# A change to a kernel

A Trainium2 kernel in raw Bass. Each change is traced through the code before it is run; then its result is given, and at the end why.

## The inputs

From the reference program:

~~~python
D_MODEL = 1024
BATCH = 1
SEQ = 512
DEPTH = 2
DEC_BATCH = 8
DEC_SEQ = 8
PAST_LEN = 2048
PAGE_SIZE = 128
D_MIX = D_MODEL
RET_HEADS = 4
RET_DK = D_MIX // 2 // RET_HEADS
RET_DV = RET_DK
RET_WIDTH = RET_HEADS * RET_DV
RET_CHUNK = 128
MLA_HEADS = 4
MLA_NOPE = 128
MLA_ROPE = 64
MLA_DV = (D_MIX - RET_WIDTH) // MLA_HEADS
MLA_WIDTH = MLA_HEADS * MLA_DV
Q_RANK = 384
KV_RANK = 256
MLA_SCALE = (MLA_NOPE + MLA_ROPE) ** -0.5
ATTN_BLOCK = 128
ROPE_BASE = 10000.0
EPS = 1e-6
GN_EPS = 1e-5
NEG_INF = -1e30
IN_COLS = 2 * RET_HEADS * RET_DK + 2 * RET_WIDTH + Q_RANK + KV_RANK + MLA_ROPE + MLA_WIDTH
kernel_name = "hymba_retention_mla_decode_step"
_drawn_inputs = setup_inputs
def setup_inputs(seed: int = 0) -> dict:
    key = jax.random.key(seed)
    ks = jax.random.split(key, 24)
    f32 = jnp.float32
    n_pages = PAST_LEN // PAGE_SIZE
    n_used = DEC_BATCH * n_pages
    n_pool = n_used + n_used // 4
    def nrm(k, shape, scale):
        return jax.random.normal(k, shape, f32) * scale
    def gain(k, n):
        return 1.0 + 0.02 * jax.random.normal(k, (DEPTH, n), f32)
    page_table = jax.random.permutation(ks[0], n_pool)[:n_used].reshape(DEC_BATCH, n_pages).astype(jnp.int32)
    return {
        "x_prompt": nrm(ks[1], (BATCH, SEQ, D_MODEL), 1.0),
        "x_sample": nrm(ks[2], (DEC_BATCH, DEC_SEQ, D_MODEL), 1.0),
        "cache_ckv": nrm(ks[3], (DEPTH, n_pool, PAGE_SIZE, KV_RANK), 1.0),
        "cache_kpe": nrm(ks[4], (DEPTH, n_pool, PAGE_SIZE, MLA_ROPE), 1.0),
        "state_ret": nrm(ks[5], (DEPTH, DEC_BATCH, RET_HEADS, RET_DK, RET_DV), 0.5),
        "page_table": page_table,
        "norm_w": gain(ks[6], D_MODEL),
        "w_in": nrm(ks[7], (DEPTH, D_MODEL, IN_COLS), D_MODEL ** -0.5),
        "q_a_norm_w": gain(ks[8], Q_RANK),
        "w_qb": nrm(ks[9], (DEPTH, Q_RANK, MLA_HEADS * (MLA_NOPE + MLA_ROPE)), Q_RANK ** -0.5),
        "qn_w": gain(ks[10], MLA_NOPE),
        "qp_w": gain(ks[11], MLA_ROPE),
        "kv_a_norm_w": gain(ks[12], KV_RANK),
        "kp_w": gain(ks[13], MLA_ROPE),
        "w_kb": nrm(ks[14], (DEPTH, KV_RANK, MLA_HEADS * MLA_NOPE), KV_RANK ** -0.5),
        "kn_w": gain(ks[15], MLA_NOPE),
        "w_vb": nrm(ks[16], (DEPTH, KV_RANK, MLA_HEADS * MLA_DV), KV_RANK ** -0.5),
        "ret_gn_w": gain(ks[17], RET_WIDTH),
        "w_out": nrm(ks[18], (DEPTH, D_MIX, D_MODEL), D_MIX ** -0.5),
    }
def setup_inputs(seed=0):
    import zlib
    import numpy as np
    out = dict(_drawn_inputs(seed))
    spreads = {}
    factors = {'cache_ckv': 2.788,
     'cache_kpe': 5.388,
     'q_a_norm_w': 8.0,
     'qn_w': 8.0,
     'qp_w': 8.0,
     'kv_a_norm_w': 2.865,
     'kp_w': 2.754,
     'kn_w': 8.0,
     'ret_gn_w': 4.887}
    for name, (base, spread) in spreads.items():
        noise = np.random.default_rng([zlib.crc32(name.encode()), seed]).standard_normal(out[name].shape)
        drawn = base * np.exp(spread * noise) if base else spread * noise
        out[name] = __import__('jax').numpy.asarray(drawn.astype(out[name].dtype))
    for name, factor in factors.items():
        out[name] = (out[name] * factor).astype(out[name].dtype)
    return out
~~~

## The kernel

This version passes the check below. Parts that the changes do not touch are left out, as marked.

~~~python
import numpy as np
import concourse.bass as bass
from concourse import mybir
from concourse.alu_op_type import AluOpType as ALU
FP32 = mybir.dt.float32
FP32R = mybir.dt.float32r
INT32 = mybir.dt.int32
ACT = mybir.ActivationFunctionType
AX = mybir.AxisListType
P = 128
DEPTH, D, SEQ = 2, 1024, 512
NB, NT = 8, 8
PAGE, NPAGE, POOL = 128, 16, 160
# ... lines 14 to 20 left out
KC = KVR // P
# ... lines 22 to 34 left out
PAIRS = NPAGE // 2
# ... lines 36 to 39 left out
HQ = H * NT
# ... lines 41 to 84 left out
def build(nc, x_prompt, x_sample, cache_ckv, cache_kpe, state_ret, page_table, norm_w, w_in, q_a_norm_w,
# ... lines 86 to 148 left out
    mx = place("mx", [P, 16, 4], FP32, at)
    at[0] = max(at[0], W_HI1 - 4 * DC * GW)
    kpe = place("kpe", [P, TILES, ROPE], FP32, at)
    GATE_AT = at[0]
    gate = place("gate", [P, 2, HW], FP32, at)
    kpe_t = nc.alloc_sbuf_tensor_at("kpe_t", [P, 2, TILES, ROPE], FP32, offset=GATE_AT)
    assert at[0] <= W_HI1
    gate_r = nc.alloc_sbuf_tensor_at("gate_r", [P, 2, HW], FP32, offset=NORM_AT)
    qsq = place("qsq", [P, H, DK + ROPE], FP32, at)
    ksq_p = place("ksq_p", [P, H, DK], FP32, at)
    qn = place("qn", [P, H, DK], FP32, at)
    qp = place("qp", [P, 3, H, ROPE], FP32, at)
    qkT = place("qkT", [P, 2 * H, P], FP32, at)
    S_AT = at[0]
    S = place("S", [P, H, DK], FP32, at)
    assert W_HI1 <= S_AT and at[0] <= W_HI1 + 4 * DC * (OG[1] - OG[0])
    on = place("on", [P, HW], FP32, at)
    read = nc.alloc_sbuf_tensor_at("read", [P, 2, HW], FP32, offset=S_AT)
    kn = place("kn", [P, H, DK], FP32, at)
    vm = place("vm", [P, GROUPS, DK], FP32, at)
    bn = nc.alloc_sbuf_tensor_at("bn", [P, H, 6], FP32, offset=NORM_AT)
    mv = nc.alloc_sbuf_tensor_at("mv", [P, H, 2], FP32, offset=NORM_AT + 96)
    prT = place("prT", [P, 2, SEQ], FP32, at)
    M_END = at[0]
    def rope_t(t):
        a, b = (0, 1) if t % 2 == 0 else (2, 3)
        n = rows(t)
        return [z[0:n, i, COLS - 2 * HW:COLS].rearrange("p (h a k) -> p h a k", h=2 * H, a=2) for i in (a, b)]
    END = nc.sbuf_usable_end // 64 * 64
    S0_AT = END - 4 * H * NB * DK
    KP_AT = S0_AT - 4 * NPAGE * ROPE
    assert M_END <= KP_AT, (M_END, KP_AT)
    wkbT = nc.alloc_sbuf_tensor_at("wkbT", [P, H, KVR], FP32, offset=KP_AT)
    S0 = nc.alloc_sbuf_tensor_at("S0", [P, H, NB, DK], FP32, offset=S0_AT)
    at = [D0]
    assert NPAGE * KVR <= H * NB * DK
    ckv = [nc.alloc_sbuf_tensor_at("ckv0", [P, NPAGE, KVR], FP32, offset=S0_AT),
           place("ckv1", [P, NPAGE, KVR], FP32, at)]
    kp = [nc.alloc_sbuf_tensor_at("kp0", [P, NPAGE, ROPE], FP32, offset=KP_AT),
          place("kp1", [P, NPAGE, ROPE], FP32, at)]
    cT_hi = place("cT_hi", [P, 2, 2 * KC, P], FP32R, at)
    cT_lo = place("cT_lo", [P, 2, 2 * KC, P], FP32R, at)
    ksq = place("ksq", [P, 2, 2, HQ + HW], FP32, at)
    kss = place("kss", [P, 2, HALF, H], FP32, at)
    kss_t = place("kss_t", [P, 2, 2, H], FP32, at)
    krs = place("krs", [P, 2, HALF, H], FP32, at)
    nope = place("nope", [P, 2, NPAGE, HQ], FP32, at)
    rot = place("rot", [P, 2, NPAGE, HQ], FP32, at)
    Pr = place("Pr", [P, 2, KT, HQ], FP32, at)
    m1 = place("m1", [P, P], FP32, at)
    m2 = place("m2", [HQ, 1], FP32, at)
    mdiag = place("mdiag", [P, HQ], FP32, at)
    den = place("den", [P, GROUPS, HQ], FP32, at)
    rden = place("rden", [P, 1], FP32, at)
    on_s = place("on_s", [P, KVR], FP32, at)
    N0 = OG[1] - OG[0]
    at[0] = max(at[0], W_HI1)
    wout0 = place("wout0", [P, 4, 2, N0], FP32, at)
    assert at[0] <= W_HI1 + 4 * DC * GW, (at[0], W_HI1)
    kpT = place("kpT", [P, 2, P], FP32, at)
    Ssc = place("Ssc", [P, 2, KT, HQ], FP32, at)
    Tn = place("Tn", [P, HALF, HQ], FP32, at)
    assert at[0] <= KP_AT, (at[0], KP_AT)
    out_s = z[0:ST, S_TILE, C_V:C_V + OG[1] - OG[0]]
    ps = nc.alloc_psum_tensor("ps", [P, 8, 512], FP32)
    layer_sems = []
    def sem(name, per_layer=True):
        s = nc.alloc_semaphore(name)
        if per_layer:
# ... lines 218 to 223 stand in the diff
    engines = ("tensor", "scalar", "vector", "gpsimd")
    arrived = {n: sem("arrived_" + n, False) for n in engines}
    go = {n: sem("go_" + n, False) for n in engines}
    const_in, pages_in = sem("const_in", False), sem("pages_in", False)
    x_in = [sem(f"x_in{t}", False) for t in range(TILES)]
    norm_in, wsmall_in, xold_in, s0_in, wout0_in = (sem(n) for n in
        ("norm_w_in", "wsmall_in", "xold_in", "s0_in", "wout0_in"))
    raw_in = [sem(f"raw_in{k}") for k in range(4)]
    page_in = [sem(f"page_in{k}") for k in range(2 * QUARTERS)]
    stage = sem("stage_done")
    out_done, state_out, x_out = sem("out_done"), sem("state_out"), sem("x_out", False)
    cleared = sem("cleared", False)
    x_sq, x_rs, x_normed, x_turned, x_hi, x_lo = (sem(n) for n in
        ("x_squared", "x_inv_root", "x_normed", "x_turned", "x_hi_kept", "x_lo_kept"))
    w_hi_ok, w_lo_ok, z_in_psum, z_kept = (sem(n) for n in
        ("w_hi_ready", "w_lo_ready", "z_in_psum", "z_kept"))
    pads_ok = sem("pads_zero")
    lat_sq, lat_rs, lat_ok, gr_tanh, gr_ok, gate_tanh, gate_ok = (sem(n) for n in
        ("latents_squared", "latents_inv_root", "latents_ready", "ret_gates_tanh", "ret_gates_ready",
         "gates_tanh", "gates_ready"))
    lat_turned, lat_kept, q_ps, q_sq, q_ss, qn_rs, qp_rs, qp_scaled, qp_ok, q_ok, q_turned, qp_turned, q_kept, qp_kept = (sem(n) for n in
        ("latents_turned", "latents_kept", "q_in_psum", "q_squared", "q_summed", "qn_inv_root", "qp_inv_root",
         "qp_scaled", "qp_ready", "qn_ready", "qn_turned", "qp_turned", "qn_kept", "qp_kept"))
    v_ps, k_ps, k_sq, k_ss, k_rs, k_ok, k_turned, k_kept, v_kept = (sem(n) for n in
        ("v_in_psum", "k_in_psum", "k_squared", "k_summed", "k_inv_root", "k_normed", "k_turned", "k_kept", "v_kept"))
    wkbT_ps, wkbT_kept, absorb_ps, absorb_kept, snew_ps, wkb_hi_ok, qkn_ok = (sem(n) for n in
        ("wkbT_in_psum", "wkbT_kept", "absorbed_in_psum", "absorbed_kept", "new_scores_in_psum",
         "wkb_hi_ready", "qkn_ready"))
    rope2, rope_mix, roped, r_turned, r_kept, a_ps, a_ok, o_ps, kvs_ps, s_ok, r_mean, r_rs, r_norm, y_ret = (
        sem(n) for n in
        ("rope_sin", "rope_mixed", "ret_roped", "ret_turned", "ret_turned_kept", "ret_scores_in_psum",
         "ret_scores_masked", "ret_out_in_psum", "ret_update_in_psum", "ret_state_ready",
         "ret_stats_ready", "ret_inv_root", "ret_out_normed", "ret_y_ready"))
    qs_ps, qs_kept, vm_ok, up_ps, up_ok, up_scaled = (sem(n) for n in
        ("step_read_in_psum", "step_read_kept", "step_v_masked", "step_update_in_psum",
         "step_state_added", "step_state_scaled"))
    sc_ps, sc_max, p_ok, pT_ps, pT_kept, po_ps, po_ok = (sem(n) for n in
        ("attn_scores_in_psum", "attn_max_ready", "attn_probs_ready", "attn_probs_turned",
         "attn_probs_kept", "attn_out_in_psum", "attn_y_ready"))
    c_turned, c_hi_ok, c_lo_ok, kp_turned, kpT_ok, kk_ps, kk_sq, kk_kept, kk_ss, kk_rs = (sem(n) for n in
        ("page_latents_turned", "page_hi_kept", "page_lo_kept", "page_kpe_turned", "page_kpe_kept",
         "page_keys_in_psum", "page_keys_squared", "page_scores_kept", "page_keys_summed", "page_inv_root"))
    qs_ok, rp_ps, rp_kept, ds_ok, m1_ok, m1_turned, m2_ok, mb_ps, sh_ok, pr_ok = (sem(n) for n in
        ("sequence_queries_beside_w", "rotary_scores_in_psum", "rotary_scores_kept", "half_scores_ready",
         "max_over_tiles", "max_turned", "max_diagonal", "max_spread", "scores_shifted", "probs_ready"))
    den_ok, den_ps, pv_ps, pv_all, on_ok, ot_ps, pv_ok = (sem(n) for n in
        ("denominators_summed", "denominators_turned", "latents_attended_a_quarter", "latents_attended", "latents_divided",
         "attended_turned", "attended_kept"))
    dy_ps, dy_ok = sem("decode_v_in_psum"), sem("decode_y_ready")
    z_s_moved, out_s_moved = sem("z_sample_lo_moved"), sem("out_sample_lo_moved")
    y_ready, y_turned, y_hi, y_lo, out_ps, x_new = (sem(n) for n in
        ("y_ready", "y_turned", "y_hi_kept", "y_lo_kept", "out_in_psum", "x_new_ready"))
    late_sems = [stage, out_done, norm_in, wsmall_in, xold_in, wout0_in, w_hi_ok, w_lo_ok,
                 y_ready, y_turned, y_hi, y_lo, out_ps, x_new, out_s_moved] + raw_in
    OUTS = 8
    X_OUTS = 6
    SMALL = 10
    def stage_end(eng, k):
        eng.drain()
        eng.sem_inc(stage, 1)
        eng.wait_ge(stage, len(engines) * (k + 1))
    def layer_end(eng, name):
        eng.drain()
        eng.sem_inc(arrived[name], 1)
        eng.wait_ge(go[name], 1)
        eng.sem_clear(go[name])
    block_cm = nc.Block()
    block = block_cm.__enter__()
# ... lines 292 to 294 left out
    def _(sp):
# ... lines 296 to 335 left out
        with sp.Fori(0, DEPTH) as L:
# ... lines 337 to 360 left out
            def load_page(seq, b, n):
                v = sp.value_load(pages[0:1, seq * NPAGE + n:seq * NPAGE + n + 1] if isinstance(seq, int)
                                  else pages[0:1, bass.ds(seq * NPAGE + n, 1)], min_val=0, max_val=POOL - 1)
# ... lines 364 to 366 left out
            def load_seq(seq, b, wait, quarters=range(QUARTERS)):
                for k in quarters:
                    numbers = [load_page(seq, b, k * QPAGES + n) for n in range(QPAGES)]
# ... lines 370 to 435 left out
    def _(pe):
        def product(out, lhs, rhs, first, last):
            (a_hi, a_lo), (b_hi, b_lo) = lhs, rhs
            pe.matmul(out, a_hi, b_hi, start=first, stop=False)
            pe.matmul(out, a_hi, b_lo, start=False, stop=False)
            return pe.matmul(out, a_lo, b_hi, start=False, stop=last)
# ... lines 442 to 467 left out
        with pe.Fori(0, DEPTH) as L:
            def tile_product(g, par, t, first):
                if first:
# ... lines 471 to 473 left out
                tile_products(ps[:, t, 0:GW], t, lambda c: w_hi[:, par, c, :], lambda c: w_lo[:, par, c, :])\
                    .then_inc(z_in_psum, 1)
            def group(g, par, first):
                pe.wait_ge(w_lo_ok, g * 4 + 4)
                for t in range(TILES):
                    tile_product(g, par, t, first)
# ... lines 480 to 712 left out
            turn_probs(3)
            scores(4)
            ret_out(1)
            attend(3)
            k_project(2)
            turn_probs(4)
            latents(3)
            scores(5)
            attend(4)
            q_turn(2)
            q_project(3)
            turn_probs(5)
            scores(6)
            k_turn(2)
            ret_turn(2)
            attend(5)
            qp_turn(2)
            ret_scores(2)
            scores(7)
            turn_probs(6)
            v_project(3)
            ret_out(2)
            attend(6)
            k_project(3)
            turn_probs(7)
            latents(S_TILE)
            scores(8)
            attend(7)
            q_project(S_TILE)
            turn_probs(8)
            scores(9)
            ret_turn(3)
            attend(8)
            q_turn(3)
            k_turn(3)
            ret_scores(3)
            scores(10)
            turn_probs(9)
            ret_out(3)
            attend(9)
            qp_turn(3)
            turn_probs(10)
            scores(11)
            attend(10)
            k_project(S_TILE)
            scores(12)
            turn_probs(11)
            ret_turn(S_TILE)
            attend(11)
            q_turn(S_TILE)
            qp_turn(S_TILE)
            scores(13)
            turn_probs(12)
            absorb()
            ret_scores(S_TILE)
            turn_probs(13)
            attend(12)
            ret_out(S_TILE)
            scores(14)
            attend(13)
            new_scores()
            scores(15)
            turn_probs(14)
            attend(14)
            turn_probs(15)
            attend(15)
            stage_end(pe, 1)
            CUT = (HQ + HW) // 2
            def turn_pair(n, b, q, use, first):
# ... lines 782 to 794 stand in the diff
            def pair_keys(n, seq, b, q, first, tiles):
                par = q % 2
                if q == 0:
                    pe.wait_ge(qs_ok, seq + 1)
                pe.wait_ge(c_lo_ok, n + 1)
                for j in tiles:
                    if not (first and q == 0):
                        pe.wait_ge(kk_kept, n * 2 + (j - 1))
                    for c in range(KC):
                        a = (cT_hi[:, par, 2 * j + c, :], cT_lo[:, par, 2 * j + c, :])
                        for k, (x, w) in enumerate(((a[0], wq_hi), (a[0], wq_lo), (a[1], wq_hi))):
                            for side in range(2):
                                w0 = b * HQ + side * CUT
# ... lines 808 to 819 stand in the diff
            def tail_max_turn(s):
                pe.wait_ge(m1_ok, s + 1)
                pe.transpose(ps[:, 7, O_MT:O_MT + P], m1[:, :], ident).then_inc(m1_turned, 1)
            def tail_max_spread(s):
                pe.wait_ge(m2_ok, s + 1)
                pe.matmul(ps[:, 7, O_MB:O_MB + HQ], ones, mdiag[:, :], start=True, stop=True)\
                    .then_inc(mb_ps, 1)
            def tail_attend(s, b):
                pe.wait_ge(pr_ok, s + 1)
                for n in range(KT):
                    g = n % GROUPS
                    rhs = c_new[:, :] if n == NPAGE else ckv[b][:, n, :]
                    m = pe.matmul(ps[g * HQ:(g + 1) * HQ, 7, O_PV:O_PV + KVR], Pr[:, b, n, :], rhs,
                                  start=n < GROUPS, stop=n + GROUPS >= KT)
                    if n % QPAGES == QPAGES - 1:
                        m.then_inc(pv_ps, 1)
                m.then_inc(pv_all, 1)
            def tail_den(s):
                pe.wait_ge(den_ok, s + 1)
                pe.matmul(ps[:, 7, O_DEN:O_DEN + 1], den[:, :, :].rearrange("p g c -> p (g c)"), ones[:, 0:1],
                          start=True, stop=True)\
                    .then_inc(den_ps, 1)
            def tail_turn(s):
                pe.wait_ge(on_ok, s + 1)
                for c in range(KC):
                    o = P + HQ + KVR + 16 + c * HQ
                    m = pe.matmul(ps[:, 7, o:o + HQ], on_s[:, c * P:(c + 1) * P], fold, start=True, stop=True)
                m.then_inc(ot_ps, 1)
            def sequence(seq, b, use, next_use, first, last):
# ... lines 849 to 862 stand in the diff
                        if q == 4:
                            tail_attend(seq - 1, 1 - b)
                        if q == 5:
                            tail_den(seq - 1)
                        if q == 6:
                            tail_turn(seq - 1)
            turn_pair(0, 0, 0, 1, True)
            sequence(0, 0, 1, 1, True, False)
            with pe.Fori(1, NB // 2) as i:
                sequence(i * 2 - 1, 1, i, i + 1, False, False)
                sequence(i * 2, 0, i + 1, i + 1, False, False)
            sequence(NB - 1, 1, NB // 2, None, False, True)
            tail_max_turn(NB - 1)
            tail_max_spread(NB - 1)
            tail_attend(NB - 1, 1)
            tail_den(NB - 1)
            tail_turn(NB - 1)
            pe.wait_ge(pv_ok, NB)
            for h in range(H):
                for c in range(KC):
                    m = pe.matmul(ps[0:ST, 0, h * DK:(h + 1) * DK], olat[:, c, h, :], wvb[:, c, h * DK:(h + 1) * DK],
                                  start=c == 0, stop=c == KC - 1)
            m.then_inc(dy_ps, 1)
            stage_end(pe, 2)
            def out_product(g, t):
                n_cols = OG[g + 1] - OG[g]
                if t == 0:
                    pe.wait_ge(w_lo_ok, 4 * NG + 4 * (g + 1))
                if g:
                    pe.wait_ge(x_new, TILES * (g - 1) + t + 1)
                else:
                    pe.wait_ge(y_lo, 2 * (t + 1))
                tile_products(ps[:, t, 0:n_cols], t, lambda c: w_hi[:, g % 2, c, 0:n_cols],
                              lambda c: w_lo[:, g % 2, c, 0:n_cols]).then_inc(out_ps, 1)
            first_group(lambda t: turn_tile(t, lambda t, c: zc(t, (C_GR if c < 4 else C_GA) + (c % 4) * P, P),
                                            y_ready, y_turned, y_lo),
                        lambda t: out_product(0, t))
            for g in range(1, 3):
                for t in range(TILES):
                    out_product(g, t)
            layer_end(pe, "tensor")
    @block.scalar
    def _(act):
        def keep_hi(t, turned, kept, scale):
            n = rows(t)
            for half in range(2):
                u = 2 * t + half
                act.wait_ge(turned, u + 1)
                cs = slice(4 * half, 4 * half + 4)
                act.activation(hT_s[:, cs, 0:ST] if t == S_TILE else hT_hi[:, cs, t * P:t * P + n],
                               ps[:, 5 + u % 3, :].rearrange("p (c n) -> p c n", c=4)[:, :, 0:n],
                               ACT.Copy, scale=scale).then_inc(kept, 1)
        act.wait_ge(const_in, 16)
        act.wait_ge(cleared, 1)
        with act.Fori(0, DEPTH) as L:
            def square_x(t):
                act.wait_ge(x_in[t], 16)
                act.activation(zc(t, D, D), zc(t, 0, D), ACT.Square, accum_out=stat[0:rows(t), t:t + 1])
                act.drain()
                act.sem_inc(x_sq, 1)
            def split(g, par, first):
                for k in range(4):
                    if k == 0 and not first:
                        act.wait_ge(z_in_psum, (g - 1) * TILES)
                    act.wait_ge(raw_in[k], 16 * (g + 1))
                    act.activation(w_hi[:, par, 2 * k:2 * k + 2, :], raw[:, k, :, :], ACT.Copy).then_inc(w_hi_ok, 1)
            def move_z(g):
                act.wait_ge(z_in_psum, TILES * g + TILES)
                dst = z[0:ST, S_TILE, g * GW:(g + 1) * GW] if isinstance(g, int) else z[0:ST, S_TILE, bass.ds(g * GW, GW)]
                act.activation(dst, ps[ST:P, S_TILE, 0:GW], ACT.Copy).then_inc(z_s_moved, 1)
# ... lines 933 to 942 left out
            def split_keys():
                act.wait_ge(wsmall_in, 16 * SMALL)
                act.activation(wq_hi[:, :, HQ:HQ + HW], wkb[:, :, :], ACT.Copy).then_inc(wkb_hi_ok, 1)
# ... lines 946 to 967 left out
            def keep_wkbT():
                act.wait_ge(wkbT_ps, 1)
                act.activation(wkbT[:, :, :].rearrange("p h (c k) -> p (h c k)", c=KC),
                               ps[:, 6:8, :].rearrange("p b n -> p (b n)"), ACT.Copy).then_inc(wkbT_kept, 1)
# ... lines 972 to 976 left out
            def keep_latents(t):
# ... lines 978 to 982 left out
                act.activation(cT[:, t % 2, :, 0:n],
                               ps[:, 0, 0:KC * P].rearrange("p (c n) -> p c n", c=KC)[:, :, 0:n],
                               ACT.Copy).then_inc(lat_kept, 1)
                act.activation(qlT[:, t % 2, :, 0:n],
                               ps[:, 1, 0:QC * P].rearrange("p (c n) -> p c n", c=QC)[:, :, 0:n],
                               ACT.Copy).then_inc(lat_kept, 1)
                act.activation(kpeT[0:ROPE, t * P:t * P + n], ps[0:ROPE, 0, KC * P:KC * P + n], ACT.Copy)\
                    .then_inc(lat_kept, 1)
            def keep_v(t):
                act.wait_ge(v_ps, t + 1)
                act.activation(V[:, t, :], ps[:, 2, :], ACT.Copy).then_inc(v_kept, 1)
# ... lines 994 to 1007 left out
            def keep_k(t):
                act.wait_ge(k_turned, t + 1)
                act.activation(knT[:, :, t * P:(t + 1) * P],
                               ps[:, 2, :].rearrange("p (h n) -> p h n", h=H), ACT.Copy).then_inc(k_kept, 1)
            def keep_q(t):
# ... lines 1013 to 1016 left out
                act.activation(qnT[:, t % 2, :, 0:n],
                               ps[:, 5, :].rearrange("p (h n) -> p h n", h=H)[:, :, 0:n],
                               ACT.Copy, scale=qkn_w[:, 0:1]).then_inc(q_kept, 1)
            def keep_qp(t):
# ... lines 1021 to 1023 left out
                if t == S_TILE:
                    act.wait_ge(pads_ok, 1)
                    for half in range(2):
                        m = act.activation(qp_s[half * ROPE:(half + 1) * ROPE, :, half, :, :].rearrange("p b h q -> p h b q"),
                                           src.rearrange("p h (b q) -> p h b q", b=NB), ACT.Copy)
                    m.then_inc(qp_kept, 1)
                else:
                    if t >= 2:
                        act.wait_ge(sc_ps, H * (t - 1))
                    act.activation(qpT[0:ROPE, t % 2, :, 0:n], src, ACT.Copy).then_inc(qp_kept, 1)
            def keep_absorbed():
                act.wait_ge(absorb_ps, 1)
                for c in range(KC):
                    act.activation(qt32[:, c, :, :, :].rearrange("p b h q -> p h b q"),
                                   ps[:, 2, c * H * ST:(c + 1) * H * ST].rearrange("p (h b q) -> p h b q", h=H, b=NB),
                                   ACT.Copy).then_inc(absorb_kept, 1)
                act.drain()
                act.activation(qt_hi[:, :, :, :, :].rearrange("p c b h q -> p (c b h q)"),
                               qt32[:, :, :, :, :].rearrange("p c b h q -> p (c b h q)"), ACT.Copy)\
                    .then_inc(absorb_kept, 1)
            def ret_keep(k):
# ... lines 1045 to 1048 left out
                act.activation(qkT[:, :, 0:n], ps[:, 6:8, :].rearrange("p b (h n) -> p (b h) n", h=H)[:, :, 0:n],
                               ACT.Copy).then_inc(r_kept, 1)
            def keep_read():
                act.wait_ge(qs_ps, 1)
                act.activation(read[:, :, :], ps[:, 6:8, :], ACT.Copy).then_inc(qs_kept, 1)
            def step_scale(h):
                act.wait_ge(up_ok, h + 1)
                act.activation(S0[:, h, :, :], S0[:, h, :, :], ACT.Copy, scale=float(np.exp(NT * np.float64(LOG_G[h]))))\
# ... lines 1057 to 1064 left out
            def keep_probs(n):
# ... lines 1066 to 1069 left out
                act.activation(prT[:, n % 2, 0:(i + 1) * P], ps[:, 5, 0:(i + 1) * P], ACT.Copy).then_inc(pT_kept, 1)
# ... lines 1071 to 1086 left out
            square_q(1)
            keep_qp(0)
            step_scale(0)
            keep_v(1)
            probs(0)
            probs(1)
            square_k(1)
            keep_probs(0)
            step_scale(1)
            keep_probs(1)
            keep_latents(2)
            step_scale(2)
            keep_q(1)
            step_scale(3)
            probs(2)
            square_q(2)
            keep_k(1)
            ret_keep(1)
            keep_probs(2)
            keep_qp(1)
            probs(3)
            keep_v(2)
            keep_probs(3)
            probs(4)
            square_k(2)
            keep_probs(4)
            keep_latents(3)
            keep_q(2)
            probs(5)
            square_q(3)
            keep_probs(5)
            keep_k(2)
            ret_keep(2)
            probs(6)
            keep_qp(2)
            keep_probs(6)
            keep_v(3)
            probs(7)
            square_k(3)
            keep_probs(7)
            keep_latents(S_TILE)
            probs(8)
            square_q(S_TILE)
            keep_probs(8)
            ret_keep(3)
            probs(9)
            keep_q(3)
            keep_k(3)
            keep_probs(9)
            probs(10)
            keep_qp(3)
            keep_probs(10)
            square_k(S_TILE)
            probs(11)
            keep_probs(11)
            probs(12)
            ret_keep(S_TILE)
            keep_q(S_TILE)
            keep_qp(S_TILE)
            keep_probs(12)
            probs(13)
            keep_absorbed()
            keep_probs(13)
            probs(14)
            keep_probs(14)
            probs(15)
            keep_probs(15)
            stage_end(act, 1)
            def keep_pair(n, q, first):
# ... lines 1156 to 1163 stand in the diff
            def square_pair(n, seq, b, q, first):
                CUT = (HQ + HW) // 2
# ... lines 1166 to 1179 stand in the diff
            def sequence(seq, b, first, last):
                for q in range(PAIRS):
                    n = seq * PAIRS + q
                    if q + 1 < PAIRS or not last:
                        keep_pair(n + 1, (q + 1) % PAIRS, first and q == 0)
                    if q == 0 and not first:
                        act.wait_ge(ds_ok, seq * 2 - 1)
                    square_pair(n, seq, b, q, first and q < 2)
                    if q == 3 and not first:
                        tail_exp(seq - 1, 1 - b)
            keep_pair(0, 0, True)
            sequence(0, 0, True, False)
            with act.Fori(1, NB // 2) as i:
                sequence(i * 2 - 1, 1, False, False)
                sequence(i * 2, 0, False, False)
            sequence(NB - 1, 1, False, True)
            tail_exp(NB - 1, 1)
            stage_end(act, 2)
            def split_out(g):
                n = OG[g + 1] - OG[g]
                if g == 0:
                    act.wait_ge(wout0_in, 16 * 4)
                for k in range(4):
                    if k == 0 and g == 1:
                        act.wait_ge(w_lo_ok, 4 * (NG + 1))
                    if k == 0 and g == 2:
                        act.wait_ge(out_ps, TILES)
                    if g:
                        act.wait_ge(raw_in[k], 16 * (NG + g))
                    act.activation(w_hi[:, g % 2, 2 * k:2 * k + 2, 0:n],
                                   raw[:, k, :, 0:n] if g else wout0[:, k, :, :], ACT.Copy).then_inc(w_hi_ok, 1)
            split_out(0)
            for t in range(TILES):
                keep_hi(t, y_turned, y_hi, 0.5)
            split_out(1)
            def move_out(g):
                act.wait_ge(out_ps, TILES * g + TILES)
                if g:
                    act.wait_ge(x_new, TILES * g)
                n_cols = OG[g + 1] - OG[g]
                act.activation(out_s[:, 0:n_cols], ps[ST:P, S_TILE, 0:n_cols], ACT.Copy).then_inc(out_s_moved, 1)
            split_out(2)
            for g in range(3):
                move_out(g)
            layer_end(act, "scalar")
    @block.vector
    def _(dve):
        def keep_lo(t, turned, hi, kept, scale):
            n = rows(t)
            for half in range(2):
                u = 2 * t + half
                dve.wait_ge(turned, u + 1)
                dve.wait_ge(hi, u + 1)
                cs = slice(4 * half, 4 * half + 4)
                hi_t = hT_s[:, cs, 0:ST] if t == S_TILE else hT_hi[:, cs, t * P:t * P + n]
                lo_t = hT_s[:, cs, ST:2 * ST] if t == S_TILE else hT_lo[:, cs, t * P:t * P + n]
                dve.scalar_tensor_tensor(
                    out=lo_t, in0=ps[:, 5 + u % 3, :].rearrange("p (c n) -> p c n", c=4)[:, :, 0:n],
                    scalar=scale, in1=hi_t.bitcast(FP32), op0=ALU.mult, op1=ALU.subtract).then_inc(kept, 1)
        dve.memset(z[ST:P, S_TILE, :], 0.0)
        dve.memset(stat[:, :], 0.0)
        dve.drain()
        dve.sem_inc(cleared, 2)
        dve.wait_ge(const_in, 16)
        with dve.Fori(0, DEPTH) as L:
            dve.wait_ge(norm_in, 16)
            def norm(t):
                n = rows(t)
                dve.wait_ge(x_rs, t + 1)
                dve.scalar_tensor_tensor(out=zc(t, H0, D), in0=zc(t, 0, D), scalar=rstat[0:n, t:t + 1],
                                         in1=norm_b[0:n, :], op0=ALU.mult, op1=ALU.mult).then_inc(x_normed, 1)
            def split(g, par):
                for k in range(4):
                    dve.wait_ge(w_hi_ok, 4 * g + k + 1)
                    dve.tensor_tensor(w_lo[:, par, 2 * k:2 * k + 2, :], raw[:, k, :, :],
                                      w_hi[:, par, 2 * k:2 * k + 2, :].bitcast(FP32), ALU.subtract)\
# ... lines 1256 to 1502 left out
            attn_out(1)
            scale_k(1)
            step_add(3)
            attn_max(2)
            sum_q(2)
            attn_max(3)
            ret_mask(1)
            attn_out(2)
            scale_qp(2)
            scale_qn(2)
            attn_max(4)
            ret_stats(1)
            attn_out(3)
            ret_state(1)
            sum_k(2)
            ret_norm(1)
            attn_max(5)
            attn_out(4)
            scale_k(2)
            sum_q(3)
            attn_max(6)
            attn_out(5)
            ret_mask(2)
            scale_qp(3)
            attn_max(7)
            scale_qn(3)
            ret_stats(2)
            attn_out(6)
            ret_state(2)
            ret_norm(2)
            attn_max(8)
            sum_k(3)
            attn_out(7)
            scale_k(3)
            sum_q(S_TILE)
            attn_max(9)
            attn_out(8)
            ret_mask(3)
            scale_qp(S_TILE)
            attn_max(10)
            scale_qn(S_TILE)
            attn_out(9)
            ret_state(3)
            ret_stats(3)
            attn_out(10)
            attn_max(11)
            ret_norm(3)
            attn_max(12)
            sum_k(S_TILE)
            attn_out(11)
            attn_max(13)
            ret_mask(S_TILE)
            attn_out(12)
            split_absorbed()
            ret_stats(S_TILE)
            ret_state(S_TILE)
            attn_out(13)
            attn_max(14)
            ret_norm(S_TILE)
            attn_max(15)
            new_scores_out()
            attn_out(14)
            attn_out(15)
            stage_end(dve, 1)
            for b in range(2):
                dve.memset(Ssc[ST:P, b, NPAGE, :], NEG)
            dve.memset(m1[:, HQ:P], 0.0)
            dve.memset(mdiag[:, :], 0.0)
            dve.drain()
# ... lines 1572 to 1578 stand in the diff
                c0 = b * (HQ + HW)
                for dst, src in ((wq_hi, qt_hi), (wq_lo, qt_lo)):
                    m = dve.tensor_copy(dst[:, :, c0:c0 + HQ],
                                        src[:, :, bass.ds(seq, 1), :, :].rearrange("p c b h q -> p c (b h q)")
                                        .bitcast(FP32))
                m.then_inc(qs_ok, 1)
            def sum_pair(n, b, q):
                dve.wait_ge(kk_sq, n * 2 + 2)
                hs, k = divmod(q, PAIRS // 2)
                c0 = HQ * (1 - b)
                dve.tensor_reduce(kss[:, hs, 2 * k:2 * k + 2, :],
# ... lines 1590 to 1596 stand in the diff
                                  nope[:, b, half, :].rearrange("p n (h q) -> p n h q", h=H),
                                  krs[:, hs, :, :].rearrange("p n (h o) -> p n h o", o=1).to_broadcast((P, HALF, H, NT)),
                                  ALU.mult)
                dve.drain()
                dve.tensor_tensor(Ssc[:, b, half, :], rot[:, b, half, :], Tn[:, :, :], ALU.add).then_inc(ds_ok, 1)
                dve.drain()
            def tail_max(s, b):
                src = s_new[0:ST, bass.ds(s, 1), :, :].rearrange("p b h q -> p (b h q)")
                dve.tensor_copy(Ssc[0:ST, b, NPAGE, :], src)
                dve.drain()
                dve.tensor_reduce(m1[:, 0:HQ], Ssc[:, b, :, :].rearrange("p n c -> p c n"), AX.X, ALU.max)\
                    .then_inc(m1_ok, 1)
            def tail_diag(s):
                dve.wait_ge(m1_turned, s + 1)
                dve.tensor_reduce(m2[:, :], ps[0:HQ, 7, 0:P], AX.X, ALU.max)
                dve.drain()
                dve.tensor_scalar(mdiag[0:HQ, :], ident[0:HQ, 0:HQ], m2[:, 0:1], None, ALU.mult).then_inc(m2_ok, 1)
            def tail_shift(s, b):
                dve.wait_ge(mb_ps, s + 1)
                dve.tensor_tensor(Ssc[:, b, :, :], Ssc[:, b, :, :],
                                  ps[:, 7, P:P + HQ].rearrange("p (o c) -> p o c", o=1)
                                  .to_broadcast((P, KT, HQ)), ALU.subtract).then_inc(sh_ok, 1)
            def tail_den(s, b):
                dve.wait_ge(pr_ok, s + 1)
                dve.tensor_reduce(den[:, 0, :], Pr[:, b, :, :].rearrange("p n c -> p c n"), AX.X, ALU.add)
                dve.drain()
                dve.tensor_copy(den[:, 1:GROUPS, :], den[:, 0:1, :].to_broadcast((P, GROUPS - 1, HQ)))\
                    .then_inc(den_ok, 1)
            def tail_divide(s):
                dve.wait_ge(den_ps, s + 1)
                dve.reciprocal(rden[:, :], ps[:, 7, P + HQ + KVR:P + HQ + KVR + 1])
                dve.drain()
                dve.tensor_scalar(on_s[:, :], ps[:, 7, P + HQ:P + HQ + KVR], rden[:, 0:1], None, ALU.mult)\
                    .then_inc(on_ok, 1)
            def tail_keep(s):
                dve.wait_ge(ot_ps, s + 1)
                for c in range(KC):
                    o = P + HQ + KVR + 16 + c * HQ
                    m = dve.tensor_copy(olat[:, c, :, bass.ds(s * NT, NT)],
                                        ps[:, 7, o:o + HQ].rearrange("p (h q) -> p h q", h=H))
                m.then_inc(pv_ok, 1)
            def sequence(seq, b, first, last):
                for q in range(PAIRS):
                    n = seq * PAIRS + q
                    if q + 1 < PAIRS or not last:
                        keep_pair(n + 1, (q + 1) % PAIRS, False)
                    if not first:
                        if q == 2:
                            tail_diag(seq - 1)
                        if q == 3:
                            tail_shift(seq - 1, 1 - b)
                        if q == 6:
                            tail_divide(seq - 1)
                        if q == 7:
                            tail_keep(seq - 1)
                    if q == 1 and not first:
                        half_scores(seq - 1, 1 - b, 1)
                        tail_max(seq - 1, 1 - b)
                    sum_pair(n, b, q)
                    if q == 4:
                        half_scores(seq, b, 0)
                        if not first:
                            tail_den(seq - 1, 1 - b)
                    if q == 5 and not last:
                        beside_w(seq + 1, 1 - b)
            beside_w(0, 0)
            keep_pair(0, 0, True)
            sequence(0, 0, True, False)
            with dve.Fori(1, NB // 2) as i:
# ... lines 1666 to 1708 left out
    def _(pool):
# ... lines 1710 to 1721 left out
        with pool.Fori(0, DEPTH) as L:
# ... lines 1723 to 1849 left out
            def pair_norms(n, s, q, first):
                hs, k = divmod(q, PAIRS // 2)
# ... lines 1852 to 1854 left out
                pool.tensor_tensor(tmp, kss[:, hs, c, :], spread_col(key_mean[:, 0:1]), ALU.mult)
# ... lines 1856 to 1858 left out
                if k == 0 and not first:
                    pool.wait_ge(ds_ok, s * 2 + (hs - 1))
                pool.tensor_tensor(krs[:, hs, c, :], tmp, spread_col(neg_half[:, 0:1]), ALU.pow)\
                    .then_inc(kk_rs, 1)
            for s in range(2):
                for q in range(PAIRS):
                    pair_norms(s * PAIRS + q, s, q, s == 0)
            with pool.Fori(1, NB // 2) as i:
                for k in range(2):
                    for q in range(PAIRS):
                        pair_norms((i * 2 + k) * PAIRS + q, i * 2 + k, q, False)
# ... lines 1870 to 1890 left out
~~~

## The check

Each version is built for the chip and then run in the instruction-level simulator with its race detector on. The run must end, and the outputs must be finite and agree with the reference within bounds. A version can fail by a data race, a semaphore race, a deadlock, NaN or inf, wrong values, a read of memory that it has not written, or a refusal by the build. The simulator fills memory that was never written with NaN and refuses most reads of bytes that still belong to an earlier tile.

## Change 1, to the kernel above

~~~diff
--- before.py
+++ after.py
@@ -218,6 +218,7 @@
             layer_sems.append(s)
         return s
     NBLK = H * S_TILE
+    TURN_BANK = (0, 6)
     TURN_AFTER = (-1, 1, 4, 8, 11)
     def mix_tile(k):
         return S_TILE if k == 0 else k - 1
@@ -782,13 +783,15 @@
                 if q % (QPAGES // 2) == 0:
                     pe.wait_ge(page_in[QUARTERS * b + q // (QPAGES // 2)], use * (2 * QPAGES * 16))
                 if not first:
-                    pe.wait_ge(c_lo_ok, n)
+                    pe.wait_ge(c_lo_ok, n - 1)
                 for j in range(2):
                     for c in range(KC):
-                        m = pe.transpose(ps[:, 0, (2 * j + c) * P:(2 * j + c + 1) * P],
+                        m = pe.transpose(ps[:, TURN_BANK[q % 2], (2 * j + c) * P:(2 * j + c + 1) * P],
                                          ckv[b][:, 2 * q + j, c * P:(c + 1) * P], ident)
                 m.then_inc(c_turned, 1)
                 if not first:
+                    pe.wait_ge(rp_kept, n - 1)
+                elif q == 1:
                     pe.wait_ge(kpT_ok, n)
                 pe.transpose(ps[:, 5, 0:P], kp[b][:, 2 * q:2 * q + 2, :].rearrange("p n k -> p (n k)"), ident)\
                     .then_inc(kp_turned, 1)
@@ -808,12 +811,14 @@
                                 m = pe.matmul(ps[:, 1 + 2 * j + side, 0:CUT], x, w[:, c, w0:w0 + CUT],
                                               start=c == 0 and k == 0, stop=c == KC - 1 and k == 2)
                     m.then_inc(kk_ps, 1)
-            def pair_rotary(n, seq, b, q, first):
+            def pair_rotary(n, seq, b, q, last):
                 par = q % 2
-                if not (first and q == 0):
+                if last and q + 1 == PAIRS:
+                    pe.wait_ge(kpT_ok, n + 1)
                     pe.wait_ge(rp_kept, n)
-                pe.wait_ge(kpT_ok, n + 1)
-                pe.matmul(ps[:, 6, 0:2 * HQ], kpT[:, par, :],
+                else:
+                    pe.wait_ge(kpT_ok, n + 2)
+                pe.matmul(ps[:, 5, P:P + 2 * HQ], kpT[:, par, :],
                           qp_s[:, bass.ds(seq, 1), :, :, :].rearrange("p b j h q -> p (b j h q)"),
                           start=True, stop=True).then_inc(rp_ps, 1)
             O_MT, O_MB, O_PV, O_DEN, O_T = 0, P, P + HQ, P + HQ + KVR, P + HQ + KVR + 1
@@ -849,14 +854,14 @@
                 for q in range(PAIRS):
                     n = seq * PAIRS + q
                     if q + 1 < PAIRS:
-                        turn_pair(n + 1, b, q + 1, use, False)
+                        turn_pair(n + 1, b, q + 1, use, first and q == 0)
                     elif not last:
                         turn_pair(n + 1, 1 - b, 0, next_use, False)
                     pair_keys(n, seq, b, q, first, (0,))
+                    pair_rotary(n, seq, b, q, last)
                     if q == 2 and not first:
                         tail_max_turn(seq - 1)
                     pair_keys(n, seq, b, q, first, (1,))
-                    pair_rotary(n, seq, b, q, first)
                     if not first:
                         if q == 2:
                             tail_max_spread(seq - 1)
@@ -1156,8 +1161,9 @@
                 par = q % 2
                 act.wait_ge(c_turned, n + 1)
                 if not first:
+                    act.wait_ge(kk_ps, n * 2 - 2)
                     act.wait_ge(rp_ps, n - 1)
-                act.activation(cT_hi[:, par, :, :].rearrange("p a n -> p (a n)"), ps[:, 0, :], ACT.Copy)\
+                act.activation(cT_hi[:, par, :, :].rearrange("p a n -> p (a n)"), ps[:, TURN_BANK[par], :], ACT.Copy)\
                     .then_inc(c_hi_ok, 1)
                 act.wait_ge(kp_turned, n + 1)
                 act.activation(kpT[:, par, :], ps[:, 5, 0:P], ACT.Copy).then_inc(kpT_ok, 1)
@@ -1166,14 +1172,15 @@
                 if not first:
                     act.wait_ge(kk_ss, n - 1)
                 for j in range(2):
+                    if j == 1:
+                        act.wait_ge(rp_ps, n + 1)
+                        act.activation(rot[:, b, 2 * q:2 * q + 2, :].rearrange("p n c -> p (n c)"),
+                                       ps[:, 5, P:P + 2 * HQ], ACT.Copy).then_inc(rp_kept, 1)
                     act.wait_ge(kk_ps, n * 2 + (j + 1))
                     act.activation(ksq[:, q % 2, j, :].rearrange("p (s c) -> p s c", s=2),
                                    ps[:, 1 + 2 * j:3 + 2 * j, 0:CUT], ACT.Square).then_inc(kk_sq, 1)
                     src = ps[:, 1 + 2 * j, 0:HQ] if b == 0 else ps[:, 2 + 2 * j, CUT - HQ:CUT]
                     act.activation(nope[:, b, 2 * q + j, :], src, ACT.Copy).then_inc(kk_kept, 1)
-                act.wait_ge(rp_ps, n + 1)
-                act.activation(rot[:, b, 2 * q:2 * q + 2, :].rearrange("p n c -> p (n c)"), ps[:, 6, 0:2 * HQ],
-                               ACT.Copy).then_inc(rp_kept, 1)
             def tail_exp(s, b):
                 act.wait_ge(sh_ok, s + 1)
                 act.activation(Pr[:, b, :, :], Ssc[:, b, :, :], ACT.Exp).then_inc(pr_ok, 1)
@@ -1572,7 +1579,7 @@
             def keep_pair(n, q, first):
                 par = q % 2
                 dve.wait_ge(c_hi_ok, n + 1)
-                dve.tensor_tensor(cT_lo[:, par, :, :].rearrange("p a n -> p (a n)"), ps[:, 0, :],
+                dve.tensor_tensor(cT_lo[:, par, :, :].rearrange("p a n -> p (a n)"), ps[:, TURN_BANK[par], :],
                                   cT_hi[:, par, :, :].rearrange("p a n -> p (a n)").bitcast(FP32),
                                   ALU.subtract).then_inc(c_lo_ok, 1)
             def beside_w(seq, b):
@@ -1590,7 +1597,7 @@
                                   ksq[:, q % 2, :, c0:c0 + HW].rearrange("p j (h k) -> p j h k", h=H),
                                   AX.X, ALU.add).then_inc(kk_ss, 1)
             def half_scores(s, b, hs):
-                dve.wait_ge(rp_kept, s * PAIRS + (hs + 1) * (PAIRS // 2))
+                dve.wait_ge(kk_kept, s * (2 * PAIRS) + (hs + 1) * PAIRS)
                 dve.wait_ge(kk_rs, s * PAIRS + (hs + 1) * (PAIRS // 2))
                 half = slice(hs * HALF, (hs + 1) * HALF)
                 dve.tensor_tensor(Tn[:, :, :].rearrange("p n (h q) -> p n h q", h=H),
~~~

### Trace

1. The diff in order.
 - `TURN_BANK = (0, 6)` is added.
 - PE `turn_pair`: latents go to bank 0 or 6 by parity, the wait becomes `c_lo_ok, n - 1`, and the bank 5 wait becomes `rp_kept, n - 1`, or `kpT_ok, n` at the first q = 1.
 - PE `pair_rotary`: output moves from bank 6 to bank 5 columns 128:192, with waits `kpT_ok, n + 2`, or `kpT_ok, n + 1` plus `rp_kept, n` at the end.
 - PE `sequence`: rotary moves between the two key products, and `turn_pair` gets `first and q == 0`.
 - ACT `keep_pair`: adds `kk_ps, n * 2 - 2` and reads `TURN_BANK[par]`.
 - ACT `square_pair`: the rot copy moves before the j = 1 work and reads bank 5.
 - DVE `keep_pair` reads `TURN_BANK[par]`. `half_scores` waits on `kk_kept` instead of `rp_kept`.

2. Parity and names. PE turns pair n+1 with q+1, or 0 at the end. ACT and DVE use `(q + 1) % PAIRS`. PAIRS is 8, so pair 1 uses bank 6, pair 7 bank 6 and pair 8 bank 0 on all three engines. `TURN_BANK` is defined in `build`, which encloses all the blocks. 4 × 128 columns fill one bank exactly. The rotary output ends at column 192 of 512 in bank 5. TensorE writes PSUM and ACT/DVE read it, which is legal.

3. Can a turn overwrite latents still being read? turn(2) waits `c_lo_ok` ≥ 1, so DVE has finished pair 0 in bank 0. DVE waited `c_hi_ok` ≥ 1 there, so ACT's read is over too. turn(1) has no wait and is the first use of bank 6 after the stage 1 rendezvous, which drains every engine. turn(8) waits ≥ 7, covering pair 6 in bank 0. turn(63) waits ≥ 62, covering pair 61. While ACT or DVE reads one parity, PE writes the other bank, so there is no collision either.

4. Bank 5 now has two tenants. Can the kpe transpose meet an ACT read?
 - turn(1): `kpT_ok` ≥ 1, so the copy of kpT(0) is done; nothing rotary is there yet.
 - turn(2): `rp_kept` ≥ 1, so rot(0) has been copied. kpT(1) must also be out: rotary(0), earlier on PE, waited `kpT_ok` ≥ 2.
 - turn(9): `rp_kept` ≥ 8 covers rot(7), and rotary(7) waited `kpT_ok` ≥ 9, covering kpT(8).
 
 Both readers are closed by waits PE itself made.

5. Can the rotary write meet an ACT read in bank 5? rotary(n) needs kpT(n+1) out, which is `kpT_ok` ≥ n+2, and rot(n−1) out. The latter comes from the preceding turn(n+1), whose wait is `rp_kept` ≥ n. rotary(0) has no predecessor. rotary(62) waits `kpT_ok` ≥ 64, and turn(63) gave `rp_kept` ≥ 62. rotary(63) has no turn before it, so it takes `kpT_ok` ≥ 64 and `rp_kept` ≥ 63 itself. Closed at every end.

6. Do flags clear a live accumulation? In the pair loop bank 5 holds only single matmuls with start=True and transposes; banks 0 and 6 only transposes. The Trainium skill (PSUM) says `first_mm` clears bits and not data, so kept columns survive. The open key groups live in banks 1 to 4, and the attend group in bank 7.

7. cT_hi and kpT are doubled by parity. Formerly rotary followed both key products, so `rp_ps` implied the keys were done. It no longer does: rotary(0) completes before keys(0, j=1). Can ACT overwrite cT_hi[0] for pair 2 too soon? `kk_ps` ≥ 2·2−2 = 2 means both products of pair 0. For n = 63 it is 124, both products of pair 61. kpT keeps `rp_ps` ≥ n−1. cT_lo is written only after that pair's `c_hi_ok`, which follows those waits. The exempt calls are n = 0 and 1, first users of each half.

8. `half_scores` lost `rp_kept`. For s = 0, hs = 0 it waits `kk_kept` ≥ 8, meaning pairs 0 to 3 with two increments each. The last increment is the j = 1 nope copy of pair 3, and the rot copy of pair 3 sits earlier on ACT. For s, hs = 1 the count is 16s + 16, pair 8s + 7. ScalarE's queue is strict FIFO by the skill's PSUM page. Does it state completion in order too? Not in so many words; but the code above relied on the same inference, its `rp_kept` wait covering the earlier nope copies, and `qp_kept` on the last of two activations does so too. Each reader is another engine with a semaphore wait, and the new order is of exactly that kind. nope is covered by the increment itself.

9. rot reuse: rot[b] for sequence s is rewritten after ACT's wait `ds_ok` ≥ 2s−1, which lies before `square_pair` at q = 0 and shows all halves of s−2 done. The move inside `square_pair` stays behind it.

10. Deadlock, start. PE turn(0), turn(1) needs kpT_ok 1: ACT keep(0) gives it. keys(0,0) needs c_lo_ok 1: DVE. rotary(0) needs kpT_ok 2: ACT keep(1) comes before square(0) and needs only turn(1). square(0) j = 0 takes kk_ps 1, then rp_ps 1, then kk_ps 2; PE issues in that order. keys(0,1) is exempt by first.

11. Deadlock, steady. turn(n+1) needs rp_kept n from square(n−1). That needs kk_ps 2n, already issued by PE, and kk_ss n−2 from DVE sums long past. keep(n+1) needs kk_ps 2n and rp_ps n, also already issued. keys(n,1) needs kk_kept 2n, all of square(n−1). No edge points forward.

12. Deadlock with tails, sequence s. At q = 3 ACT stops in `tail_exp` after square(8s+3) until sh_ok. That needs DVE `tail_shift` at q = 3 and PE `tail_max_spread` at q = 2. DVE's keep(8s+4) there needs ACT keep(8s+4), before the stop, and PE turn(8s+4), whose rp_kept 8s+3 comes from square(8s+2). Then rotary(8s+4) needs keep(8s+5), after `tail_exp`, which is released without it. `tail_max_turn` at q = 2 now sits behind rotary(8s+2), which needs ACT keep(8s+3); that needs turn(8s+3) and keys(8s+1), both issued. `half_scores(s−1, 1)` at q = 1 needs kk_kept 16s, from square(8s−1), finished earlier on ACT. No cycle.

13. The end: rotary(63) needs rp_kept 63 from square(62), which ACT runs after keep(63); keep(63) needs only turn(63). Free. The SP waits for page reuse are left out; no kp or ckv read moves later relative to `tail_attend`, and increment totals are unchanged.

14. Values: rotary reads the same kpT half and `qp_s` columns, the copy reads the same 64 columns PE wrote, and each is waited for by `rp_ps` ≥ n+1. Weighing all this, no fault was found. The riskiest access is the shared bank 5, closed by `rp_kept, n - 1` together with `kpT_ok, n + 2`; the next is cT_hi reuse, closed by `kk_ps, n * 2 - 2`. The forecast is a pass.

Verdict before the run: it passes the check (chance of passing: 91 in 100).

### Result

The version passed the check. It also gave the right result on a Trainium2 chip.

## Why change 1 passed

A near version failed with a data race:

~~~text
PsumBankConflict: PSUM bank conflict (core 0): PE WRITE(ps) and the earlier Activation READ(ps) both use PSUM bank 5, partitions 0-31, and nothing orders them: the earlier instruction is Activation instruction #619 and engine PE is only synchronized with Activation instructions through #618.
Prior Instruction I-6712 : ACT Activation wait:S[rotary_scores_in_psum]>=63 out=[dt.float32@rot_121_set+896:[[1024, 128], [1, 64]]] in=[dt.float32@ps_set+2688:[[4096, 128], [1, 64]], 0, 1, 0] func=ActivationFunctionType.Copy  update:S[rotary_scores_kept]++1
[cut]
~~~

From that version to this one:

~~~diff
--- before.py
+++ after.py
@@ -814,5 +814,9 @@
             def pair_rotary(n, seq, b, q, last):
                 par = q % 2
-                pe.wait_ge(kpT_ok, n + (1 if last and q + 1 == PAIRS else 2))
+                if last and q + 1 == PAIRS:
+                    pe.wait_ge(kpT_ok, n + 1)
+                    pe.wait_ge(rp_kept, n)
+                else:
+                    pe.wait_ge(kpT_ok, n + 2)
                 pe.matmul(ps[:, 5, P:P + 2 * HQ], kpT[:, par, :],
                           qp_s[:, bass.ds(seq, 1), :, :, :].rearrange("p b j h q -> p (b j h q)"),
@@ -1594,5 +1598,5 @@
                                   AX.X, ALU.add).then_inc(kk_ss, 1)
             def half_scores(s, b, hs):
-                dve.wait_ge(rp_kept, s * PAIRS + (hs + 1) * (PAIRS // 2))
+                dve.wait_ge(kk_kept, s * (2 * PAIRS) + (hs + 1) * PAIRS)
                 dve.wait_ge(kk_rs, s * PAIRS + (hs + 1) * (PAIRS // 2))
                 half = slice(hs * HALF, (hs + 1) * HALF)
~~~

The tightest place is the last rotary product. Bank 5 now holds both the kpe transpose and the rotary output, and PE may write `ps[:, 5, P:P + 2 * HQ]` only after ACT has copied the previous pair's output, which sits in the same columns. For pairs 1 to 62, `turn_pair(n + 1)` just before has waited `rp_kept` ≥ n. Pair 63 has no later turn, so `pe.wait_ge(rp_kept, n)` asks for 63.

The near version lacked that line. Its message shows ACT reading bank 5 into `rot` after `rotary_scores_in_psum` ≥ 63: the copy for pair 62, Activation #619. `pair_keys(63, j=0)` had waited `kk_kept` ≥ 125, the first nope copy of pair 62. In the code that copy comes directly before the rot copy, so it matches #618. `kpT_ok` ≥ 64 comes earlier still. The message states the deciding rule: PE and ACT in one bank need an order. The Trainium skill (PSUM) says the same per bank and quadrant, different columns included.

The near version also kept `rp_kept` in `half_scores`. With the rot copy moved before the j = 1 work, that no longer covers the last nope copy, and `kk_rs` reaches back only to the Square before it. At the printed calls DVE has already waited for ACT work behind that copy: `sum_pair` of pair 8s+4 for hs = 0, or of the next sequence's first pair for hs = 1, waits for a later Square. After pair 63 no later pair gives such a wait, so the last half, whose call is in the lines left out, is likely a second race, not run alone; `kk_kept` closes it.

The trace in hindsight. The forecast was right. Step 5 decided it: it singled out rotary(63), which has no turn before it, and gave `rp_kept` ≥ 63, the very order missing in the near version. Step 8 rightly tied `half_scores` to the last nope copy, at counts 8 and 16s + 16.

One statement is false. Step 13: "keep(63) needs only turn(63)". It also waits `kk_ps` ≥ 124 and `rp_ps` ≥ 62. PE issues both before turn(63), and so before rotary(62), the first product that waits for kpT(63); the no-cycle finding stands.

The result settles, for this version, the doubt about the left-out SP page waits in step 13 and the trust in ACT's order in step 8.

To carry over. When a PSUM output moves into a bank that another engine still reads, check the wait before each write on the first and last trips too, where the neighbouring call that carried the wait is absent. When a copy moves ahead of another on its engine, recheck every wait that used its semaphore to cover both.
